# A change to a kernel

A Trainium2 kernel in Tile. Each change is traced through the code before it is run; then its result is given, and at the end why.

## The inputs

From the reference program:

~~~python
D_MODEL = 2048
BATCH = 1
SEQ = 256
DEPTH = 1
GRID_W = 64
CTX_LEN = 256
EPS = 1e-6
ATT_HEADS = 16
ATT_KV_HEADS = 4
ATT_GROUP = ATT_HEADS // ATT_KV_HEADS
ATT_HEAD_DIM = 128
ATT_WIDTH = ATT_HEADS * ATT_HEAD_DIM
ATT_KV_WIDTH = ATT_KV_HEADS * ATT_HEAD_DIM
WINDOW = 128
Q_BLOCK = 128
ROPE_BASE = 10000.0
HG_HEADS = 16
HG_EXPAND = 128
HG_HEAD_V = 128
HG_FDIM = HG_HEADS * HG_EXPAND
HG_VDIM = HG_HEADS * HG_HEAD_V
CHUNK = 64
LB_REST_INIT = 1.5
N_BRANCH = 2
OFF_ATT_Q = 0
OFF_ATT_K = OFF_ATT_Q + ATT_WIDTH
OFF_ATT_V = OFF_ATT_K + ATT_KV_WIDTH
OFF_ATT_G = OFF_ATT_V + ATT_KV_WIDTH
OFF_HG_Q = OFF_ATT_G + ATT_WIDTH
OFF_HG_FF = OFF_HG_Q + HG_FDIM
OFF_HG_FB = OFF_HG_FF + HG_FDIM
OFF_HG_I = OFF_HG_FB + HG_FDIM
OFF_HG_G = OFF_HG_I + HG_VDIM
OFF_MERGE = OFF_HG_G + HG_VDIM
IN_COLS = OFF_MERGE + N_BRANCH * D_MODEL
kernel_name = 'hybrid_hgrn2_swa_sink_block'
_drawn_inputs = setup_inputs
def setup_inputs(seed: int = 0) -> dict:
    key = jax.random.key(seed)
    ks = jax.random.split(key, 17)
    f32 = jnp.float32
    nrm = lambda k, shape: jax.random.normal(k, shape, dtype=f32)
    return {
        'x': nrm(ks[0], (BATCH, SEQ, D_MODEL)),
        'c': nrm(ks[1], (BATCH, D_MODEL)),
        'ctx': nrm(ks[2], (BATCH, CTX_LEN, D_MODEL)),
        'c_ctx': nrm(ks[3], (D_MODEL,)),
        'w_ada': nrm(ks[4], (DEPTH, D_MODEL, 3 * D_MODEL)) * (0.5 * D_MODEL ** -0.5),
        'b_ada': nrm(ks[5], (DEPTH, 3 * D_MODEL)) * 0.02,
        'norm_gain': 1.0 + 0.02 * nrm(ks[6], (DEPTH, D_MODEL)),
        'w_in': nrm(ks[7], (DEPTH, D_MODEL, IN_COLS)) * D_MODEL ** -0.5,
        'b_merge': nrm(ks[8], (DEPTH, N_BRANCH, D_MODEL)) * 0.02,
        'lb_logits_fwd': (0.1 * nrm(ks[9], (DEPTH + 1, HG_FDIM))).at[-1].add(LB_REST_INIT),
        'lb_logits_bwd': (0.1 * nrm(ks[10], (DEPTH + 1, HG_FDIM))).at[-1].add(LB_REST_INIT),
        'hgrn_norm_gain': 1.0 + 0.02 * nrm(ks[11], (DEPTH, HG_VDIM)),
        'w_o_hgrn': nrm(ks[12], (DEPTH, HG_VDIM, D_MODEL)) * HG_VDIM ** -0.5,
        'sink_logits': nrm(ks[13], (DEPTH, ATT_HEADS)) * 0.5,
        'w_o_attn': nrm(ks[14], (DEPTH, ATT_WIDTH, D_MODEL)) * ATT_WIDTH ** -0.5,
        'w_out': nrm(ks[15], (DEPTH, D_MODEL, D_MODEL)) * D_MODEL ** -0.5,
        'final_norm_gain': 1.0 + 0.02 * nrm(ks[16], (D_MODEL,)),
    }
def setup_inputs(seed=0):
    import zlib
    import numpy as np
    out = dict(_drawn_inputs(seed))
    spreads = {}
    factors = {'ctx': 6.502,
     'c_ctx': 3.121,
     'b_ada': 5.965,
     'norm_gain': 8.0,
     'b_merge': 21.596,
     'lb_logits_fwd': 2.936,
     'lb_logits_bwd': 2.984,
     'hgrn_norm_gain': 39.943,
     'sink_logits': 8.0,
     'final_norm_gain': 8.418}
    for name, (base, spread) in spreads.items():
        noise = np.random.default_rng([zlib.crc32(name.encode()), seed]).standard_normal(out[name].shape)
        drawn = base * np.exp(spread * noise) if base else spread * noise
        out[name] = jnp.asarray(drawn.astype(out[name].dtype))
    for name, factor in factors.items():
        out[name] = (out[name] * factor).astype(out[name].dtype)
    return out
~~~

## The kernel

This version passes the check below. Parts that the changes do not touch are left out, as marked.

~~~python
from contextlib import ExitStack
import concourse.bass as bass
import concourse.tile as tile
from concourse import mybir
from concourse._compat import with_exitstack
F32 = mybir.dt.float32
F32R = mybir.dt.float32r
U8 = mybir.dt.uint8
AF = mybir.ActivationFunctionType
ALU = mybir.AluOpType
PSUM = bass.MemoryType.PSUM
P = 128
D = 2048
T = 256
KT = D // P
HD = 128
EPS = 1e-6
NEG = -3.0e38
PRIO = 100000
C_Q, C_K, C_V, C_G = 0, 2048, 2560, 3072
C_HQ, C_FF, C_FB, C_HI, C_HG = 5120, 7168, 9216, 11264, 13312
C_MA, C_MB = 15360, 17408
# ... lines 23 to 29 left out
def block_kernel(ctx: ExitStack, tc: tile.TileContext, x, c, cx, c_ctx, w_ada, b_ada, norm_gain, w_in,
                 b_merge, lb_f, lb_b, hg_gain, w_oh, sink, w_oa, w_out, fin_gain, cst, msk, out):
    nc = tc.nc
    pe, act, dve, pool = nc.tensor, nc.scalar, nc.vector, nc.gpsimd
    def pl(name, bufs=1, **kw):
        return tc.tile_pool(name=name, bufs=bufs, **kw)
    few = ctx.enter_context(pl("few", side="right"))
    fp = ctx.enter_context(pl("fp", side="right"))
    pad = ctx.enter_context(pl("pad"))
    base = ctx.enter_context(pl("base"))
    wp = ctx.enter_context(pl("wp"))
    pj = ctx.enter_context(pl("pj", 4, space=PSUM))
    ps = ctx.enter_context(pl("ps", 1, space=PSUM))
    dram = ctx.enter_context(pl("dram", space=bass.MemoryType.DRAM))
    def row_bcast(src, n):
        return bass.AP(src.tensor, src.offset, [[0, P], [1, n]])
    def wload(w, row0, nk, col0, ncol, rp=None):
        raw = (rp or wp).tile([P, 1024], F32, tag="raw", name="raw", bufs=8 if rp else 5)
        rv = raw[:, : len(col0) * nk * ncol].rearrange("p (g k c) -> p g k c", g=len(col0), k=nk)
# ... lines 49 to 55 stand in the diff
        h = wp.tile([P, 1024], F32R, tag="wh", name="wh", bufs=3)
# ... lines 57 to 63 stand in the diff
        return parts if isinstance(col0, tuple) else parts[0]
    def mm3(o, s, m, first, last):
        pe.matmul(o, s[0], m[0], start=first, stop=False)
        pe.matmul(o, s[0], m[1], start=False, stop=False)
        pe.matmul(o, s[1], m[0], start=False, stop=last)
# ... lines 69 to 76 left out
    def proj_tok_g(w, col0, src, toks):
        banks = [bank() for _ in toks]
        for k0 in range(0, KT, 2):
            h, lo = wchunk(w, k0 * P, 2, col0, 512)
            mm_high_first([(banks[i], src(k0 + j, t), (h[:, j, :], lo[:, j, :]), k0 + j == 0, k0 + j == KT - 1)
                           for j in range(2) for i, t in enumerate(toks)])
            yield len(toks) * 6 * 512
        return banks
    def result(g):
        while True:
            try:
                next(g)
            except StopIteration as e:
                return e.value
    def proj_tok(*a):
        return result(proj_tok_g(*a))
# ... lines 93 to 106 left out
    def proj_col_x_g(w, col0):
        banks = [bank() for _ in range(2)]
        for k0 in range(0, KT, 4):
            h, lo = wchunk(w, k0 * P, 4, col0, 256)
            parts = [(banks[i], slice(i * P, (i + 1) * P), j) for j in range(4) for i in range(2)]
            for o, cs_, j in parts:
                pe.matmul(o.rearrange("p (a t) -> p a t", a=2), h[:, j, cs_], xHL[:, :, k0 + j, :T],
                          start=k0 + j == 0, stop=False)
            for o, cs_, j in parts:
                pe.matmul(o[:, :T], lo[:, j, cs_], xH[:, k0 + j, :T], start=False, stop=k0 + j == KT - 1)
            yield 24 * T
        return banks
    def halves_sum(bank_, tag, bufs):
        o = base.tile([P, 512], F32, tag=tag, name="hsum", bufs=bufs)
        act.activation(o[:, :T], bank_[:, T:], AF.Copy)
# ... lines 122 to 130 left out
    xHL = base.tile([P, 2, KT, 512], F32R, tag="xHL", name="xHL")
# ... lines 132 to 142 left out
    def x_st(kt, t):
# ... lines 144 to 151 left out
    def gate_end(acc, g):
# ... lines 153 to 156 left out
        dve.tensor_reduce(red, tq.rearrange("p (q k) -> p q k", q=4), mybir.AxisListType.X, ALU.add)
        gv = gcol[:, 4 * g: 4 * g + 4]
        dve.tensor_tensor(gv, red, gv, op=ALU.add)
    def forget(banks, d, h0, F):
        for i in range(2):
            sg = base.tile([P, 512], F32, tag="sm", name="sg", bufs=3)
            act.activation(sg, banks[i], AF.Sigmoid)
            dve.tensor_scalar(F[:, i, :], sg, lbc[:, 2 + d, h0 + i: h0 + i + 1],
# ... lines 165 to 169 left out
    F_dr = [[dram.tile([P, 1024], F32, name=f"F{d}_{n}") for n in range(8)] for d in range(2)]
    v_dr = [[dram.tile([P, 1024], F32, name=f"v{g}_{t}") for t in range(2)] for g in range(4)]
    hg_dr = [dram.tile([P, 1024], F32, name=f"hg{g}") for g in range(4)]
    ma_dr = [dram.tile([P, 1024], F32, name=f"ma{n}") for n in range(4)]
    mb_dr = [dram.tile([P, 1024], F32, name=f"mb{n}") for n in range(4)]
    kv_dr = [[dram.tile([P, 1024], F32, name=f"kv{i}_{t}") for t in range(2)] for i in range(2)]
    qr_dr = [dram.tile([P, 1024], F32, name=f"qr{j}") for j in range(4)]
    q_dr = [[dram.tile([P, 1024], F32, name=f"q{j}_{z}") for z in range(2)] for j in range(4)]
    ag_dr = [dram.tile([P, 1024], F32, name=f"ag{j}") for j in range(4)]
    FIRST = (("F0", 2), ("F1", 1), ("F0", 2))
    with pl("st", reuse_waits="tile") as st:
        acc0 = fp.tile([P, 2, 512], F32, tag="acc", name="acc0")
        cT = acc0[:, 1, :].rearrange("p (k r) -> p k r", r=32)
        mod = st.tile([P, 2, KT, 2], F32, name="mod")
        rows = st.tile([48, P], F32, name="rows")
# ... lines 185 to 190 left out
        X = st.tile([P, 4, D], F32, name="X")
        rv = lambda a: a.rearrange("(r p) -> r p", p=P)
        with tc.high_priority(3 * PRIO):
            for i in range(4):
                nc.sync.dma_start(X[:, i, :], (x if i < 2 else cx)[(i % 2) * P: (i % 2 + 1) * P, :])
# ... lines 196 to 199 left out
            act.activation(csig, crow[:32], AF.Sigmoid)
# ... lines 201 to 207 left out
        nc.gpsimd.dma_start(rows[0:32, :], b_ada[0:4096].rearrange("(r p) -> r p", p=P))
        nc.gpsimd.dma_start(rows[32:48, :], rv(norm_gain))
        tp = ps.tile([P, 512], F32, tag="tp", name="tp")
        pe.transpose(tp[:, :48], rows, ident[:48, :48])
        dve.tensor_copy(cols[:, :48], tp[:, :48])
        dve.tensor_scalar(cols[:, 16:32], cols[:, 16:32], 1.0, None, op0=ALU.add)
        dgx = base.tile([P, 512], F32, tag="bb", name="dgx", bufs=2)
        ones = base.tile([P, 512], F32, tag="bb", name="onesx", bufs=2)[:, :P]
        pool.memset(ones, 1.0)
        rsb = acc0[:, 0, :]
        def turn_x(i):
            for n in range(4):
                junk = base.tile([P, 512], F32, tag="sm", name="junk", bufs=3)
                h = X[:, i, n * 512: (n + 1) * 512]
# ... lines 222 to 226 left out
            with tc.high_priority(PRIO):
                dve.tensor_reduce(ssx[:, i: i + 1], ssy[:, i, :], mybir.AxisListType.X, ALU.add)
                rstd_of(ssx[:, i: i + 1], D, rsx[:, i: i + 1])
                dve.tensor_scalar(dgx[:, i * P: (i + 1) * P], ident, rsx[:, i: i + 1], None, op0=ALU.mult)
            for n in range(4):
                blk = X[:, i, n * 512: (n + 1) * 512]
# ... lines 233 to 235 left out
                if n % 2:
                    act.activation(blk, tk, AF.Copy)
                else:
                    dve.tensor_copy(blk, tk)
        def spread_rs():
            pr_ = ps.tile([P, 512], F32, tag="al2", name="prs")
            pe.matmul(pr_, ones, dgx, start=True, stop=True)
            with tc.high_priority(2 * PRIO):
                act.activation(rsb, pr_, AF.Copy)
        def modulation(k, n):
            w = n * P
            pa = ps.tile([P, 512], F32, tag="al1", name="pa")
            for k0 in range(0, KT, 4):
                rv_ = st.tile([P, 2, 4, 256], F32, tag="raw", name="raw", bufs=4)[:, :, :, :w]
# ... lines 250 to 256 left out
            part = base.tile([P, 512], F32, tag="bb", name="part", bufs=2)
            with tc.high_priority(2 * PRIO):
                e = w if k == 0 else 2 * w
                act.activation(part[:, :e], pa[:, :e], AF.Copy)
# ... lines 261 to 267 left out
            with tc.high_priority(2 * PRIO):
                dve.tensor_reduce(red[:, : 2 * n], tq[:, : 2 * w].rearrange("p (q g r) -> p q r g", q=2 * n, g=4)
                                  [:, :, 0:2, :], mybir.AxisListType.X, ALU.add)
# ... lines 271 to 278 left out
        def modulate(kt, between=None, behind=None):
            xm = base.tile([P, 512], F32, tag="sm", name="xm", bufs=3)
            with tc.high_priority(2 * PRIO):
                for i, m in enumerate(halves(xm)):
                    xv_ = X[:, 2 * i: 2 * i + 2, kt * P: (kt + 1) * P]
# ... lines 284 to 311 left out
        def first_loads(u, k, n):
            raws[u] = [wload(w_in, k * P, n, (co,), nc_)[0][:, : n * nc_] for co, nc_ in ((C_FF, 512), (C_FB, 256))]
        def first_highs(u, n):
            tg, nb = FIRST[u % 3]
            f = [wp.tile([P, 1024], F32R, tag=tg_, name=tg_, bufs=3)[:, : n * 512] for tg_ in ("wh", "wl")]
            qt = fp.tile([P, 2, 512], F32R, tag=tg, name="wq", bufs=nb)
            q = [qt[:, r, : n * 256] for r in range(2)]
            for hl, raw in zip((f, q), raws[u]):
                act.activation(hl[0], raw, AF.Copy)
# ... lines 321 to 323 left out
            return [lambda hl=hl, raw=raw: dve.tensor_tensor(hl[1], raw, hl[0].bitcast(F32), op=ALU.subtract)
                    for hl, raw in zip((f, q), raws[u])]
        def first_pieces(first, u, k, n):
            for kt in range(k, k + n):
                last = kt == KT - 1
                parts = [[], [], []]
                for b in range(3):
                    h, lo = chunks[u][b]
                    for i in range(2):
                        cs_ = slice(i * P, (i + 1) * P)
                        parts[b].append((first[b][i], h[:, kt - k, cs_], lo[:, kt - k, cs_]))
# ... lines 335 to 353 left out
        def take(g, n):
            for _ in range(n):
                next(g, None)
# ... lines 357 to 368 left out
        with tc.manual_schedule(engines={mybir.EngineType.PE, mybir.EngineType.SP, mybir.EngineType.Activation,
# ... lines 370 to 384 left out
            for u, (k, n) in enumerate(UNITS):
# ... lines 386 to 394 left out
                for i, _ in enumerate(first_pieces(first, u, k, n)):
# ... lines 396 to 398 left out
        with tc.manual_schedule(engines={mybir.EngineType.PE, mybir.EngineType.SP}):
            for b, (d, h0) in enumerate(((0, 0), (1, 0), (0, 2))):
                tg, nb = FIRST[b]
                ff = fp.tile([P, 2, 512], F32, tag=tg, name="ff", bufs=nb)
                with tc.high_priority(2 * PRIO):
# ... lines 404 to 406 left out
        mkf = wp.tile([P, 1024], F32, tag="raw", name="mkf", bufs=5)[:, : 32 * len(LEVELS)]
# ... lines 408 to 414 left out
    def half(a, h):
        return a.rearrange("p (a h t) -> p a h t", a=2, h=2)[:, :, h, :]
    def pairs_of(a):
        return a.rearrange("p (a t) -> p a t", a=2)
# ... lines 419 to 431 stand in the diff
        fetch(0, 0)
        yield
        for g in range(4):
            for k0 in range(KT):
                gate_chunk(accT[:, 0, :], g, k0)
                if (g, k0) != (3, KT - 1):
                    fetch(g + (k0 + 1) // KT, (k0 + 1) % KT)
# ... lines 439 to 443 left out
        grow_ = base.tile([P, 512], F32, tag="sm", name="grow", bufs=3)
        act.activation(grow_[:KT, :P], tg[:KT, :P], AF.Copy)
        nc.gpsimd.dma_start(gate_rows, grow_[:KT, :P])
    with pl("sp", reuse_waits="tile") as sp:
        S = sp.tile([P, 2, 4, 8, T], F32R, name="S")
        t_at = [0]
        def tmp():
            t_at[0] ^= 1
            return sp.tile([P, 1024], F32, tag="T", name="T") if t_at[0] else \
                fp.tile([P, 1024], F32, tag="acc", name="T")
        def token_sums(g):
            def a(h, kh):
                return [X[:, 8 * kh + 4 * g: 8 * kh + 4 * g + 4, :].rearrange("p k (a h t) -> p k a h t", a=2, h=2)
                        [:, :, :, h, :].bitcast(F32) for X in (xH, xL)]
            def v(t):
                return t.rearrange("p (k a t) -> p k a t", k=4, a=2)
            def put(i, t):
                ks = slice(4 * g, 4 * g + 4)
                dst = [S[:, z, i, ks, :].rearrange("p k t -> p (k t)") for z in range(2)]
                act.activation(dst[0], t, AF.Copy)
                dve.tensor_tensor(dst[1], t, dst[0].bitcast(F32), op=ALU.subtract)
            def step(out, x_, y_, op):
                dve.tensor_tensor(out, x_, y_, op=op)
            a11, a12, a21, a22 = a(0, 0), a(0, 1), a(1, 0), a(1, 1)
            p, q = tmp(), tmp()
            step(v(p), a21[0], a22[0], ALU.add)
            step(v(q), a21[1], a22[1], ALU.add)
            step(p, p, q, ALU.add)
            put(0, p)
            step(v(q), v(p), a11[0], ALU.subtract)
            step(v(q), v(q), a11[1], ALU.subtract)
            put(1, q)
            for i, b in ((3, a12), (2, a22)):
                step(v(p), b[0], v(q), ALU.subtract)
                step(v(p), v(p), b[1], ALU.add)
                put(i, p)
# ... lines 480 to 485 left out
        def combos(b):
            def sub(o, x_, y_):
                with tc.high_priority(PRIO):
# ... lines 489 to 501 left out
        def two(src):
            h = wp.tile([P, 1024], F32R, tag="wh", name="wh", bufs=3)
            lo = wp.tile([P, 1024], F32R, tag="wl", name="wl", bufs=3)
            with tc.high_priority(PRIO):
                act.activation(h, src, AF.Copy)
                dve.tensor_tensor(lo, src, h.bitcast(F32), op=ALU.subtract)
            return h, lo
        def quad_col(d, h0):
            co = (C_FF, C_FB)[d] + h0 * HD
            b = {n: wload(w_in, 1024 * (n[0] == "2"), 8, (co + HD * (n[1] == "2"),), HD)[0]
# ... lines 512 to 514 left out
            sg = [base.tile([P, 512], F32, tag="sm", name="sg", bufs=3) for _ in range(2)]
            s15 = fp.tile([P, 2, 512], F32, tag="F1", name="s15")
            su = None
            def joined(m, s, dst):
                dve.tensor_tensor(s, m, s, op=ALU.add)
                dve.tensor_tensor(dst, pairs_of(s[:, :T]), pairs_of(s[:, T:]), op=ALU.add)
            for (i, _, mv), src in zip(ORDER, combos(b)):
# ... lines 522 to 529 left out
                with tc.high_priority(2 * PRIO):
                    if i < 2:
                        act.activation(s15[:, i, :], m_[i], AF.Copy)
                    elif i == 2:
                        su = base.tile([P, 512], F32, tag="bb", name="su", bufs=2)
                        act.activation(su, m_[0], AF.Copy)
                    elif i == 3:
                        joined(m_[1], su, half(sg[1], 0))
                    elif i == 4:
                        joined(m_[0], s15[:, 1, :], half(sg[1], 1))
                    elif i == 5:
                        joined(m_[2], s15[:, 0, :], half(sg[0], 0))
                    else:
                        act.activation(half(sg[0], 1), pairs_of(m_[0][:, T:]), AF.Copy)
                        dve.tensor_tensor(half(sg[0], 1), pairs_of(m_[0][:, :T]), half(sg[0], 1), op=ALU.add)
            F = fp.tile([P, 2, 512], F32, tag="F0", name="F0", bufs=2)
            for i in (1, 0):
                act.activation(sg[i], sg[i], AF.Sigmoid)
                act.activation(F[:, i, :], sg[i], AF.Identity, scale=lbc[:, 2 + d, h0 + i: h0 + i + 1],
                               bias=lbc[:, d, h0 + i: h0 + i + 1])
            nc.scalar.dma_start(F_dr[d][h0 // 2], F.rearrange("p i t -> p (i t)"))
        def quad_tok(col0, dst):
            m_ = [None] * 7
            out = [fp.tile([P, 2, 512], F32, tag="F0", name="vo", bufs=2) for _ in range(2)]
# ... lines 554 to 556 left out
            def done_with(i):
                def place(t, c):
                    return out[t][:, :, c * T: (c + 1) * T]
                with tc.high_priority(2 * PRIO):
                    if i < 2:
                        sn[i] = base.tile([P, 512], F32, tag="sm", name="sn", bufs=3)
                        act.activation(sn[i], m_[i], AF.Copy)
                    elif i == 2:
                        sn[2] = base.tile([P, 512], F32, tag="bb", name="sn", bufs=2)
                        add(sn[2], m_[2], sn[0])
                    elif i == 3:
                        sn[3] = base.tile([P, 512], F32, tag="bb", name="sn", bufs=2)
# ... lines 569 to 577 left out
            for s in range(2):
                b = {n: wload(w_in, 1024 * (n[0] == "2") + 512 * s, 4, (col0 + T * (n[1] == "2"),), T)[0]
# ... lines 580 to 592 left out
                        o = m_[i][:, z * T: (z + 1) * T]
                        pe.matmul(o, st_(4 * s + k)[:, 0, z, :], lo[:, k, :], start=False,
                                  stop=s == 1 and k == 3 and z == 1, skip_group_check=True)
                    if s == 1:
                        done_with(i)
# ... lines 598 to 614 stand in the diff
            for n in range(1, 8):
# ... lines 616 to 627 stand in the diff
    zero = few.tile([P, 1], F32, name="zero")
    pool.memset(zero, 0.0)
    zeros = zero.to_broadcast([P, T])
    def ctx_decay(F, ds):
        rev = lambda a: bass.AP(a.tensor, a.offset + T - 2, [list(a.ap[0]), [-1, T - 1]])
        for d in ds:
            e = base.tile([P, 512], F32, tag="sm", name="e", bufs=3).rearrange("p (h t) -> p h t", h=2)
            for i in range(2):
                if d == 0:
                    pool.memset(e[:, i, T - 1: T], 1.0)
                    dve.tensor_tensor_scan(rev(e[:, i, 0: T - 1]), rev(F[0][:, i, T + 1: 512]), zeros[:, : T - 1], 1.0,
                                           ALU.mult, ALU.add)
                else:
                    pool.memset(e[:, i, 0:1], 1.0)
                    dve.tensor_tensor_scan(e[:, i, 1:T], F[1][:, i, T: 511], zeros[:, : T - 1], 1.0, ALU.mult, ALU.add)
            dve.scalar_tensor_tensor(F[d][:, :, T:], F[d][:, :, T:], -1.0, e, op0=ALU.add, op1=ALU.mult)
    def pair(g, p, F, banks_q):
# ... lines 645 to 648 left out
        E = [F[d][:, :, T:] for d in range(2)]
# ... lines 650 to 654 left out
        for d in range(2):
            act.activation(v3(A[:, 3 * d, :]), F[d][:, :, 0:T], AF.Identity, scale=-1.0, bias=1.0)
        for i in range(2):
            qs = halves_sum(banks_q[i], "sm", 3)
            qi = qT[:, i * T: (i + 1) * T]
            act.activation(qi, qs, AF.Sigmoid)
            dve.tensor_tensor(qi, qi, qs, op=ALU.mult)
        dve.tensor_tensor(v3(A[:, 2, :]), v3(qT), F[0][:, :, 0:T], op=ALU.mult)
        dve.tensor_tensor(v3(A[:, 1, :]), v3(qT), F[1][:, :, 0:T], op=ALU.mult)
# ... lines 664 to 669 left out
        fc = [F[d][:, :, T:] for d in range(2)]
        kslot = {1: Kmt[:, 0], 2: Kmt[:, 1], 4: fc[0], 8: Kmt[:, 0], 16: qk[:, 0], 32: F[0][:, :, :T], 64: accT[:, 1]}
        qslot = {1: fc[1], 2: accT[:, 1], 8: Kmt[:, 1], 16: qk[:, 1], 32: fc[0]}
        def copies(b):
            for slots, a in ((kslot, 0), (qslot, 1)):
                if b in slots:
                    dst, src = slots[b], mix(a, 3 - 2 * a, 0, 512, b)
                    if len(dst.shape) == 3:
                        for h in range(2):
                            act.activation(dst[:, h].rearrange("p (n two b) -> p n two b", two=2, b=b),
                                           mix(a, 3 - 2 * a, h * T, T, b), AF.Copy)
                    else:
                        act.activation(dst.rearrange("p (n two b) -> p n two b", two=2, b=b), src, AF.Copy)
        def cut(slot, t0, n):
            return slot[:, t0 // T, t0 % T: t0 % T + n] if len(slot.shape) == 3 else slot[:, t0: t0 + n]
        def level(al, c0, b):
            n = 64 if b == 64 else 32
            for a in range(4):
                for g in range(4):
                    s0 = a * P + 32 * g
                    t0 = a * P + (32 * (g ^ 1) if b == 32 else 64 * (1 - g // 2) if b == 64 else 32 * g)
                    o = al[32 * g: 32 * g + 32, c0 + a * n: c0 + a * n + n]
# ... lines 692 to 700 left out
        def keep(al, c0, b):
            if b == 64:
                for c in range(2):
                    hf = slice(64 * c, 64 * c + 64)
                    act.activation(AT[hf, 0:4, 64 * (1 - c): 64 * (2 - c)],
                                   al[hf, c0: c0 + 256].rearrange("p (a b) -> p a b", a=4), AF.Copy)
                return
            src = al[:, c0: c0 + P].rearrange("p (a b) -> p a b", a=4)
            if b in (0, 32):
                act.activation(near[:, :, b: b + 32], src, AF.Copy)
# ... lines 711 to 713 left out
        def spread():
            for g in range(4):
                rows = slice(32 * g, 32 * g + 32)
                for z in range(2):
                    c0 = 32 * (g ^ z)
                    act.activation(AT[rows, 0:4, c0: c0 + 32], near[rows, :, 32 * z: 32 * z + 32], AF.Copy)
        tots = {}
        def grow(b):
            n2 = 512 // (2 * b)
            if b == 1:
                even = [F[d][:, :, 0:T].rearrange("p h (n two) -> p h n two", two=2)[:, :, :, 0] for d in range(2)]
                odd = [F[d][:, :, 0:T].rearrange("p h (n two) -> p h n two", two=2)[:, :, :, 1] for d in range(2)]
# ... lines 726 to 747 left out
        wT = X2[:, 1024:].rearrange("p (a s) -> p a s", a=8)
        for d in range(2):
            tw = ps.tile([P, 512], F32, tag=alt(), name="tw")
            for i in range(2):
                for s in range(2):
# ... lines 753 to 759 stand in the diff
        yield 0.5
        so = hp.tile([P, 2, 512], F32, tag="so", name="so")
        qslot[64] = so[:, 1]
        S = so[:, 0, :].rearrange("p (d h v) -> p d h v", d=2, h=2)
# ... lines 764 to 768 left out
                    pe.matmul(o, wT[:, 4 * d + 2 * i + s, :], vc[:, s, i * HD: (i + 1) * HD],
                              start=s == 0, stop=s == 1)
        act.activation(so[:, 0, :], sb, AF.Copy, scale=-1.0)
        grow(1)
# ... lines 773 to 779 stand in the diff
        for b in (4, 8, 16, 32):
            grow(b)
            copies(2 * b)
# ... lines 783 to 789 stand in the diff
        kt = ps.tile([P, 512], F32, tag="o", name="kt")
        for d in range(2):
            for i in range(2):
                pe.transpose(kt[:, (2 * d + i) * P: (2 * d + i + 1) * P], A[:, 3 * d, i * T + d * P: i * T + (d + 1) * P],
                             ident)
        KT = Kmt[:, 0, :]
        act.activation(KT, kt, AF.Copy)
# ... lines 797 to 803 stand in the diff
            for i in range(2):
                c0 = (2 * d + i) * HD
                pe.matmul(own[:, c0: c0 + HD], KT[:, c0: c0 + HD], v[:, d, i * HD: (i + 1) * HD],
                          start=True, stop=True)
        for d in range(2):
            for i in range(2):
# ... lines 810 to 816 stand in the diff
            for i in range(2):
                o = ob[:, t, i, :]
                hv = slice(i * HD, (i + 1) * HD)
                ht = slice(i * T + t * P, i * T + (t + 1) * P)
# ... lines 821 to 835 left out
        def turned():
# ... lines 837 to 840 left out
            for i in range(2):
# ... lines 842 to 844 left out
                act.activation(bH[:, h, :], tv, AF.Copy, scale=gc)
# ... lines 846 to 849 left out
    def weave(g, filler):
        ahead = step = 0
        while True:
            with tc.high_priority(2 * PRIO if 2 <= step < 6 else PRIO // 2):
                want = next(g, None)
            step += 1
            if want is None:
                break
            ahead -= want * STEP
            while ahead < 0:
                got = next(filler, None)
                if got is None:
                    break
                ahead += got
        run(filler)
    def load_values(g, p):
        cl = slice(p * T, (p + 1) * T)
        for z in (1, 0):
# ... lines 868 to 881 stand in the diff
        tmp = base.tile([P, 4, 2, 2, 32], F32, tag="bb", name="rt", bufs=2)
        sv = src.rearrange("p (h a s d) -> p h a s d", h=4, a=2, s=2)
        sn = cs[:, K_SIN + t * HD: K_SIN + (t + 1) * HD].rearrange("p (a s d) -> p a s d", a=2, s=2)
        for s in range(2):
            dve.tensor_tensor(tmp[:, :, :, s, :], sv[:, :, :, 1 - s, :],
                              sn[:, :, s, :].unsqueeze(1).to_broadcast([P, 4, 2, 32]), op=ALU.mult)
        tf = tmp.rearrange("p (r h) a s d -> p r h (a s d)", r=2)
        dve.tensor_tensor(dst, dst, tf, op=ALU.add)
    XH, XL = xH[:, :, T:], xL[:, :, T:]
# ... lines 891 to 901 stand in the diff
            pe.transpose(tk[:, j * P: (j + 1) * P], src[:, j * HD: (j + 1) * HD], ident)
        tk = tk.rearrange("p (r c) -> p r c", r=dst[0].shape[1])
        act.activation(dst[0], tk, AF.Copy, scale=scale)
        dve.scalar_tensor_tensor(dst[1], tk, scale, dst[0].bitcast(F32), op0=ALU.mult, op1=ALU.subtract)
    def attn_keys(z, t):
# ... lines 907 to 923 stand in the diff
            qr = base.tile([P, 512], F32, tag="sm", name="qr", bufs=3)
            nc.gpsimd.dma_start(qr, qr_dr[j][:, t * 512: (t + 1) * 512])
            def then():
                q = [XL[:, 8 + 4 * z + 2 * t: 10 + 4 * z + 2 * t, :] for z in range(2)]
                turn_tile(qr, q, HD ** -0.5)
                for z in range(2):
                    nc.gpsimd.dma_start(q_dr[j][z][:, t * 512: (t + 1) * 512].rearrange("p (r c) -> p r c", r=2),
                                        q[z].bitcast(F32))
            return then
        bq = yield from proj_tok_g(w_in, C_Q + 512 * j, x_st, range(2))
# ... lines 934 to 951 stand in the diff
            F[d] = fp.tile([P, 2, 512], F32, tag=f"F{d}", name=f"F{d}", bufs=2 - d)
# ... lines 953 to 976 stand in the diff
        for i in range(SIDE[n]):
            if i in (7, 10, 13, 16):
                tasks_on()
            got = next(side, None)
            if got is None:
                break
            units += got
            if at and units >= at[0] * STEP:
                at.pop(0)
                next(steps, None)
            yield got
        if n < 7:
            F = result(steps)
            res[:] = [F, (yield from proj_col_x_g(w_in, C_HQ + 2 * (n + 1) * HD))]
        else:
            run(side)
    def with_gates(filler):
        for got in filler:
            count[0] += got
            if count[0] >= 1.25 * STEP:
                count[0] -= 1.25 * STEP
                with tc.issue_after(last_lo[0]):
                    next(gate, None)
            yield got
    y = [None] * 4
    with tc.manual_schedule(engines={mybir.EngineType.PE}):
        accT = fp.tile([P, 2, 512], F32, tag="acc", name="acc")
# ... lines 1004 to 1007 left out
        with tc.high_priority(2 * PRIO):
            res = [result(load_forgets(0)), None]
        res[1] = result(proj_col_x_g(w_in, C_HQ))
# ... lines 1011 to 1021 left out
    def part_a(n):
        by = yield from proj_tok_g(w_oh, n * 512, b_st, range(2))
        merged.extend((n, t, by[t]) for t in range(2))
    run(gate)
    def k_mov(j):
        return XH[:, 2 * j: 2 * j + 2, :], XL[:, 2 * j: 2 * j + 2, :]
    def v_st(kt, j):
        r, co = 8 + 2 * kt + j // 2, (j % 2) * HD
        return XH[:, r, co: co + HD], XL[:, r, co: co + HD]
    sgb = {}
    Q_TAGS = (("v", "qk"), ("gate", "so"))
    G_TAGS = ((hp, "Km"), (fp, "acc"))
# ... lines 1034 to 1037 left out
    with tc.manual_schedule(engines={mybir.EngineType.PE}):
        sk = few.tile([P, 16], F32, name="sk")
        pool.tensor_copy(sk[:, 0:1], gcol[:, 0:1])
        nc.gpsimd.dma_start(sk, row_bcast(sink, 16))
# ... lines 1042 to 1045 left out
        def load_gates(j, st):
            st["g"] = gt_tile(j, [P, 4, T], "ga")
            nc.gpsimd.dma_start(st["g"].rearrange("p h t -> p (h t)"), ag_dr[j])
        def attend(sts):
            prs, pTs = {}, {}
            def scores(n):
# ... lines 1052 to 1054 left out
                mm3(sc.rearrange("p (a k) -> p a k", a=2), [X[:, t, i, :] for X in sts[j]["q"]], k_mov(j), True, True)
# ... lines 1056 to 1059 left out
                dve.tensor_reduce(mx[:, 0:1], sc, mybir.AxisListType.X, ALU.max)
                dve.tensor_scalar(mx[:, 1:2], mx[:, 0:1], sk[:, h: h + 1], -1.0, op0=ALU.max, op1=ALU.mult)
                tg, nb = ("bb", 2) if n % 4 == 3 else ("sm", 3)
                pr = base.tile([P, 512], F32, tag=tg, name="pr", bufs=nb)
# ... lines 1064 to 1067 left out
                act.activation(pr, pr, AF.Copy, scale=mx[:, 2:3])
                prs[n] = pr
            def turned(n):
# ... lines 1071 to 1077 left out
                split(pT[0][:, :, i, :], pT[1][:, :, i, :], tk)
            def values(m):
# ... lines 1080 to 1082 left out
                for kt in range(4):
                    mm3(ob, v_st(kt, j), [X[:, kt].rearrange("p h t -> p (h t)") for X in pT], kt == 0, kt == 3)
                br = base.tile([P, 4, P], F32, tag="bb", name="br", bufs=2)
# ... lines 1086 to 1088 left out
                split(xH[:, hs, t * P: (t + 1) * P], xL[:, hs, t * P: (t + 1) * P], br)
            for n in range(36):
# ... lines 1091 to 1096 left out
                if n < 32:
                    with tc.high_priority(2 * PRIO):
                        scores(n)
                yield
                with tc.high_priority(2 * PRIO):
                    if n % 4 == 3 and n > 3:
                        values(n // 4 - 1)
# ... lines 1104 to 1106 left out
        def fill():
            for n in range(4):
                for k, _ in enumerate(part_a(n)):
# ... lines 1110 to 1112 left out
            while merged:
                merge()
                yield
        def merge():
            n, t, b = merged.pop(0)
            with tc.issue_after(last_lo[0]):
# ... lines 1119 to 1123 left out
        def load_y(n):
            y[n] = hp.tile([P, 2, 512], F32, tag="qk", name="y") if n == 3 else \
                fp.tile([P, 2, 512], F32, tag="F0" if n < 2 else "F1", name="y", bufs=2 if n < 2 else 1)
            nc.gpsimd.dma_start(y[n].rearrange("p t c -> p (t c)"), ma_dr[n])
# ... lines 1128 to 1130 left out
        for i, _ in enumerate(attend(sts)):
            if i % 2 == 0:
                next(filler, None)
        run(filler)
# ... lines 1135 to 1137 left out
    for t in range(2):
        nc.sync.dma_start(xv[t], x[t * P: (t + 1) * P, :])
        if t == 0:
            nc.sync.dma_start(fg[0], row_bcast(fin_gain[:1024], 1024))
        nc.gpsimd.dma_start(gt[t], row_bcast(gate_rows[8 * t: 8 * t + 8, :], 1024))
    def part_b(n):
        by = proj_tok(w_oa, n * 512, x_st, range(2))
        for t in range(2):
            yt = base.tile([P, 512], F32, tag="sm", name="yt", bufs=3)
# ... lines 1147 to 1153 left out
        for t in range(2):
            ks = slice(4 * n, 4 * n + 4)
            split(XH[:, ks, t * P: (t + 1) * P], XL[:, ks, t * P: (t + 1) * P], tks[t])
    def load_merge(n):
        sgb[n] = gt_tile(n, [P, 2, 512], "sgb")
        nc.gpsimd.dma_start(sgb[n].rearrange("p t c -> p (t c)"), mb_dr[n])
# ... lines 1160 to 1164 left out
    def y_st(kt, t):
        sl = slice(t * P, (t + 1) * P)
        return XH[:, kt, sl], XL[:, kt, sl]
# ... lines 1168 to 1170 left out
    def settle(t, bo, c0, width, slot):
        cl = slice(c0, c0 + width)
        ch = slice(c0 % 1024, c0 % 1024 + width)
        ht = base.tile([P, 512], F32, tag="bb", name="ht", bufs=2)[:, :width]
        dve.tensor_tensor(ht, bo, gt[c0 // 1024][:, ch], op=ALU.mult)
        dve.tensor_tensor(xv[t][:, cl], xv[t][:, cl], ht, op=ALU.add)
        sq = base.tile([P, 512], F32, tag="sm", name="fsq", bufs=3)[:, :width]
        act.activation(sq, xv[t][:, cl], AF.Square, accum_out=ssf[:, t, slot: slot + 1])
        dve.tensor_tensor(xv[t][:, cl], xv[t][:, cl], fg[c0 // 1024][:, ch], op=ALU.mult)
    lw = [fp.tile([P, 4, 256], F32, tag=tg, name="lw", bufs=nb) for tg, nb in FIRST] + \
        [fp.tile([P, 4, 256], F32, tag="acc", name="lw")]
    fg[1] = at.tile([P, 1024], F32, tag="qk", name="fg")
    nc.gpsimd.dma_start(fg[1], row_bcast(fin_gain[1024:], 1024))
# ... lines 1184 to 1186 left out
    def last_weights(i):
        ks = slice(4 * i, 4 * i + 4)
        dve.tensor_tensor(lw[i], lw[i], gt[1][:, 768:].unsqueeze(1).to_broadcast([P, 4, 256]), op=ALU.mult)
        split(bH[:, ks, :], bL[:, ks, :], lw[i])
# ... lines 1191 to 1206 left out
    for t in range(2):
        settle(t, bo[t][:, :256], D - 512, 256, 3)
        tot = fin[:, 12 + t: 13 + t]
        dve.tensor_reduce(tot, ssf[:, t, 0:4], mybir.AxisListType.X, ALU.add)
        dve.tensor_scalar(tot, tot, 1.0 / D, EPS, op0=ALU.mult, op1=ALU.add)
    for t in range(2):
# ... lines 1213 to 1216 left out
        with tc.high_priority(PRIO):
# ... lines 1218 to 1220 left out
            sq = base.tile([P, 512], F32, tag="sm", name="fsq", bufs=3)[:, :256]
# ... lines 1222 to 1224 left out
        for c0, c1, on_act in ((0, 512, True), (512, 1024, False), (1024, 1536, True), (1536, D, False)):
            o_ = xv[t][:, c0: c1]
            if on_act:
                act.activation(o_, o_, AF.Copy, scale=rs)
            else:
                e = min(c1, D - 256)
                dve.tensor_scalar(xv[t][:, c0: e], xv[t][:, c0: e], rs, None, op0=ALU.mult)
# ... lines 1232 to 1234 left out
            (nc.scalar if on_act else nc.sync).dma_start(out[t * P: (t + 1) * P, c0: c1], o_)
def _constants():
# ... lines 1237 to 1240 left out
    row, col = (tok // 64).astype(np.float32), (tok % 64).astype(np.float32)
# ... lines 1242 to 1255 left out
def kernel(**inputs):
# ... lines 1257 to 1261 left out
    ins = {
# ... lines 1263 to 1271 left out
    for name, v in ins.items():
        v = np.ascontiguousarray(v)
        arrays[f"in_{name}_dram"] = v
        args.append(nc.dram_tensor(f"in_{name}_dram", v.shape, mybir.dt.from_np(v.dtype), kind="ExternalInput").ap())
    args.append(nc.dram_tensor("out_0_dram", (T, D), F32, kind="ExternalOutput").ap())
# ... lines 1277 to 1280 left out
~~~

## The check

Each version is built for the chip and then run in the instruction-level simulator with its race detector on. The run must end, and the outputs must be finite and agree with the reference within bounds. A version can fail by a data race, a semaphore race, a deadlock, NaN or inf, wrong values, a read of memory that it has not written, or a refusal by the build. The simulator fills memory that was never written with NaN and refuses most reads of bytes that still belong to an earlier tile. Tile gives a tile its slot at its first write; tiles of one tag take their slots in the order in which the code first writes them, while other ready work may be reordered; a deadlock over slots is found when the kernel is built.

## Change 1, to the kernel above

~~~diff
--- before.py
+++ after.py
@@ -49,7 +49,12 @@
         for g, co in enumerate(col0):
             nc.sync.dma_start(rv[:, g], w[row0: row0 + nk * P, co: co + ncol].rearrange("(k p) c -> p k c", p=P))
         return raw, rv
-    last_lo = [None]
+    last_hi, last_lo = [None], [None]
+    def behind_chunk():
+        both = ExitStack()
+        both.enter_context(tc.issue_after(last_hi[0]))
+        both.enter_context(tc.issue_after(last_lo[0]))
+        return both
     def wchunk(w, row0, nk, col0, ncol):
         cl = col0 if isinstance(col0, tuple) else (col0,)
         raw, rv = wload(w, row0, nk, cl, ncol)
@@ -57,7 +62,7 @@
         lo = wp.tile([P, 1024], F32R, tag="wl", name="wl", bufs=3)
         n = len(cl) * nk * ncol
         with tc.high_priority(PRIO):
-            act.activation(h[:, :n], raw[:, :n], AF.Copy)
+            last_hi[0] = act.activation(h[:, :n], raw[:, :n], AF.Copy).ins
             last_lo[0] = dve.tensor_tensor(lo[:, :n], raw[:, :n], h[:, :n].bitcast(F32), op=ALU.subtract).ins
         parts = [(h[:, g * nk * ncol: (g + 1) * nk * ncol].rearrange("p (k c) -> p k c", k=nk),
                   lo[:, g * nk * ncol: (g + 1) * nk * ncol].rearrange("p (k c) -> p k c", k=nk)) for g in range(len(cl))]
@@ -419,13 +424,33 @@
     def run(g):
         for _ in g:
             pass
+    outs, tasks, task = [], [], [None]
+    def send():
+        while outs:
+            o = outs.pop(0)
+            nc.scalar.dma_start(*o[:2])
+            tasks.extend(o[2:])
     def output_gate(g):
         bg = yield from proj_tok_g(w_in, C_HG + 512 * g, x_st, range(2))
         for t in range(2):
             sg = base.tile([P, 512], F32, tag="sm", name="sgg", bufs=3)
             act.activation(sg, bg[t], AF.Sigmoid)
             dve.tensor_tensor(sg, bg[t], sg, op=ALU.mult)
-            nc.gpsimd.dma_start(hg_dr[g][:, t * 512: (t + 1) * 512], sg)
+            outs.append((hg_dr[g][:, t * 512: (t + 1) * 512], sg))
+    def bias_row(row, n, late=None):
+        bb = base.tile([P, 512], F32, tag="bb", name="bb", bufs=2)
+        if late is not None:
+            pool.tensor_copy(bb[:, 0:1], late)
+        nc.gpsimd.dma_start(bb, row_bcast(b_merge[row: row + 1, n * 512: (n + 1) * 512], 512))
+        return bb
+    def merge_out(row, n):
+        bb = bias_row(row, n)
+        bm = yield from proj_tok_g(w_in, (C_MA, C_MB)[row] + n * 512, x_st, range(2))
+        for t in range(2):
+            sg = base.tile([P, 512], F32, tag="sm", name="sgm", bufs=3)
+            dve.tensor_tensor(sg, bm[t], bb, op=ALU.add)
+            act.activation(sg, sg, AF.Sigmoid)
+            nc.scalar.dma_start((ma_dr, mb_dr)[row][n][:, t * 512: (t + 1) * 512], sg)
     def gates():
         def fetch(g, k0):
             nc.gpsimd.dma_start(wg, w_ada[k0 * P: (k0 + 1) * P, 4096 + 512 * g: 4608 + 512 * g])
@@ -598,17 +623,12 @@
             for t in range(2):
                 nc.gpsimd.dma_start(dst[t], out[t].rearrange("p a c -> p (a c)"))
         with tc.manual_schedule(engines={mybir.EngineType.PE}):
-            bv0 = proj_tok(w_in, C_HI, x_st, range(4))
-            for g in range(2):
-                token_sums(g)
-            for t in range(2):
-                vo = fp.tile([P, 2, 512], F32, tag="F0", name="vo", bufs=2)
-                with tc.high_priority(2 * PRIO):
-                    act.activation(vo[:, 0, :], bv0[t], AF.Copy)
-                    dve.tensor_copy(vo[:, 1, :], bv0[2 + t])
-                nc.gpsimd.dma_start(v_dr[0][t], vo.rearrange("p a c -> p (a c)"))
-            run(output_gate(0))
-            for g in range(1, 4):
+            for n, g in enumerate((output_gate(0), output_gate(1), output_gate(2), merge_out(0, 0))):
+                run(g)
+                send()
+                if n < 2:
+                    token_sums(n)
+            for g in range(4):
                 quad_tok(C_HI + 512 * g, v_dr[g])
             for i, co in enumerate((C_K, C_V)):
                 quad_tok(co, kv_dr[i])
@@ -616,12 +636,6 @@
                 for d in range(2):
                     if (d, n) != (0, 1):
                         quad_col(d, 2 * n)
-    def bias_row(row, n, late=None):
-        bb = base.tile([P, 512], F32, tag="bb", name="bb", bufs=2)
-        if late is not None:
-            pool.tensor_copy(bb[:, 0:1], late)
-        nc.gpsimd.dma_start(bb, row_bcast(b_merge[row: row + 1, n * 512: (n + 1) * 512], 512))
-        return bb
     hp = ctx.enter_context(pl("hg", reuse_waits="tile"))
     bH = hp.tile([P, KT, T], F32R, name="bH")
     bL = hp.tile([P, KT, T], F32R, name="bL")
@@ -753,7 +767,7 @@
                     pe.transpose(tw[:, (2 * i + s) * P: (2 * i + s + 1) * P], E[d][:, i, s * P: (s + 1) * P], ident)
             act.activation(wT[:, 4 * d: 4 * d + 4, :], tw.rearrange("p (a b) -> p a b", a=4), AF.Copy)
         copies(1)
-        yield 2.0
+        yield 1.75
         for f in done:
             f()
         done[:] = []
@@ -773,7 +787,7 @@
         copies(2)
         grow(2)
         copies(4)
-        yield 1.75
+        yield 1.5
         a1 = al_bank()
         for z, b in enumerate((0, 1, 2, 4)):
             level(a1, z * P, b)
@@ -783,7 +797,7 @@
         grow(64)
         for z, b in enumerate((0, 1, 2, 4)):
             keep(a1, z * P, b)
-        yield 4.0
+        yield 3.5
         a3, a4 = al_bank(), al_bank()
         for al, c0, b in ((a3, 0, 8), (a3, P, 16), (a3, 2 * P, 32), (a4, 0, 64)):
             level(al, c0, b)
@@ -797,7 +811,7 @@
         for al, c0, b in ((a3, 0, 8), (a3, P, 16), (a3, 2 * P, 32), (a4, 0, 64)):
             keep(al, c0, b)
         spread()
-        yield 1.25
+        yield 1.0
         S2 = X2[:, 512:1024].rearrange("p (d h v) -> p d h v", d=2, h=2)
         own = al_bank()
         for d in range(2):
@@ -810,7 +824,7 @@
                 c0 = (2 * d + i) * HD
                 dve.scalar_tensor_tensor(S2[:, d, i, :], S[:, d, i, :], tots[128][:, d, 2 * i + d: 2 * i + d + 1],
                                          own[:, c0: c0 + HD], op0=ALU.mult, op1=ALU.add)
-        yield 1.25
+        yield 1.0
         ob = ps.tile([P, 2, 2, HD], F32, tag="o", name="ob")
         for t in range(2):
             tq = slice(t * P, (t + 1) * P)
@@ -868,14 +882,6 @@
             for t in range(2):
                 nc.gpsimd.dma_start(vv[:, z, t, :], v_dr[g][t].rearrange("p (a c) -> p a c", a=2)[:, z, cl])
         nc.gpsimd.dma_start(hg, hg_dr[g].rearrange("p (t c) -> p t c", t=2)[:, :, cl])
-    def merge_out(row, n):
-        bb = bias_row(row, n)
-        bm = yield from proj_tok_g(w_in, (C_MA, C_MB)[row] + n * 512, x_st, range(2))
-        for t in range(2):
-            sg = base.tile([P, 512], F32, tag="sm", name="sgm", bufs=3)
-            dve.tensor_tensor(sg, bm[t], bb, op=ALU.add)
-            act.activation(sg, sg, AF.Sigmoid)
-            nc.scalar.dma_start((ma_dr, mb_dr)[row][n][:, t * 512: (t + 1) * 512], sg)
     def rope(dst, src, t):
         cos = cs[:, K_COS + t * HD: K_COS + (t + 1) * HD].unsqueeze(1).unsqueeze(1).to_broadcast([P, 2, 2, HD])
         dve.tensor_tensor(dst, src.rearrange("p (r h d) -> p r h d", r=2, h=2), cos, op=ALU.mult)
@@ -891,11 +897,8 @@
     def split(dh, dl, src, **kw):
         act.activation(dh, src, AF.Copy, **kw)
         dve.tensor_tensor(dl, src, dh.bitcast(F32), op=ALU.subtract)
-    tasks, task = [], [None]
     def tasks_on():
-        if task[0]:
-            task[0]()
-        task[0] = tasks.pop(0)() if tasks else None
+        task[0] = (task[0]() if task[0] else None) or (tasks.pop(0)() if tasks else None)
     def turn_tile(src, dst, scale=1.0):
         tk = ps.tile([P, 512], F32, tag="tp", name="tkt")
         for j in range(4):
@@ -907,17 +910,24 @@
         def fetch():
             kr = base.tile([P, 512], F32, tag="sm", name="kr", bufs=3)
             nc.gpsimd.dma_start(kr, kv_dr[0][t][:, z * 512: (z + 1) * 512])
-            if z == 0:
-                kx, kr = kr, base.tile([P, 512], F32, tag="sm", name="kx", bufs=3)
-                rope(kr.rearrange("p (r h d) -> p r h d", r=2, h=2), kx, t)
-            return lambda: turn_tile(kr, [X[:, z: 8: 2, t * P: (t + 1) * P] for X in (XH, XL)])
+            dst = [X[:, z: 8: 2, t * P: (t + 1) * P] for X in (XH, XL)]
+            if z:
+                return lambda: turn_tile(kr, dst)
+            def rotate():
+                kx = base.tile([P, 512], F32, tag="sm", name="kx", bufs=3)
+                with behind_chunk():
+                    rope(kx.rearrange("p (r h d) -> p r h d", r=2, h=2), kr, t)
+                return lambda: turn_tile(kx, dst)
+            return rotate
         return fetch
     def attn_values():
         for t in range(4):
             vr = base.tile([P, 512], F32, tag="sm", name="vr", bufs=3)
             nc.gpsimd.dma_start(vr, kv_dr[1][t % 2][:, (t // 2) * 512: (t // 2 + 1) * 512])
+            yield
             rows = slice(8 + 2 * t, 10 + 2 * t)
-            split(XH[:, rows, :], XL[:, rows, :], vr.rearrange("p (r c) -> p r c", r=2))
+            with behind_chunk():
+                split(XH[:, rows, :], XL[:, rows, :], vr.rearrange("p (r c) -> p r c", r=2))
             yield
     def attn_queries(j):
         def fetch(t):
@@ -934,18 +944,23 @@
         for t in range(2):
             qr = base.tile([P, 512], F32, tag="sm", name="qr", bufs=3)
             rope(qr.rearrange("p (r h d) -> p r h d", r=2, h=2), bq[t], t)
-            nc.gpsimd.dma_start(qr_dr[j][:, t * 512: (t + 1) * 512], qr)
-            tasks.append(lambda t=t: fetch(t))
+            outs.append((qr_dr[j][:, t * 512: (t + 1) * 512], qr, lambda t=t: fetch(t)))
     def attn_gates(j):
         for hf in range(2):
-            bg = yield from proj_col_x_g(w_in, C_G + 512 * j + 256 * hf)
+            cols_ = proj_col_x_g(w_in, C_G + 512 * j + 256 * hf)
+            for k in range(4):
+                yield next(cols_)
+                if k == 0 and outs:
+                    with behind_chunk():
+                        send()
+            bg = result(cols_)
             for i, b in enumerate(bg):
                 gs = halves_sum(b, "bb", 2)
                 sg = base.tile([P, 512], F32, tag="sm", name="sga", bufs=3)[:, :T]
                 act.activation(sg, gs, AF.Sigmoid)
                 dve.tensor_tensor(sg, sg, gs, op=ALU.mult)
                 c0 = (2 * hf + i) * T
-                nc.gpsimd.dma_start(ag_dr[j][:, c0: c0 + T], sg)
+                outs.append((ag_dr[j][:, c0: c0 + T], sg))
     def load_forgets(n):
         F = [None, None]
         for d in range(2):
@@ -953,24 +968,29 @@
             nc.gpsimd.dma_start(F[d].rearrange("p i t -> p (i t)"), F_dr[d][n])
             yield
         for d in range(2):
-            ctx_decay(F, (d,))
+            with behind_chunk() if last_lo[0] else ExitStack():
+                ctx_decay(F, (d,))
             yield
         return F
     def side_work():
-        values = attn_values()
+        values, NB = attn_values(), 16
         tasks.extend(attn_keys(z, t) for z in range(2) for t in range(2))
-        blocks = (output_gate(1), merge_out(0, 0), output_gate(2), attn_queries(0), merge_out(0, 1), output_gate(3),
+        blocks = (attn_queries(0), merge_out(0, 1), output_gate(3),
                   attn_queries(1), merge_out(0, 2), attn_gates(0), merge_out(0, 3), attn_queries(2), merge_out(1, 0),
                   attn_gates(1), merge_out(1, 1), attn_queries(3), merge_out(1, 2), attn_gates(2), merge_out(1, 3),
                   attn_gates(3))
         for n, g in enumerate(blocks):
             for k, got in enumerate(g):
                 yield got
-                if n > 16 and k % 2:
+                if outs and k == 0:
+                    with behind_chunk():
+                        send()
+                if n > NB - 3:
                     next(values, None)
             yield 0
+        send()
     side = side_work()
-    SIDE = (20, 20, 20, 20, 20, 20, 20, 31)
+    SIDE = (17, 17, 17, 17, 17, 17, 17, 25)
     def inputs(n, res):
         units, F, at = 0, None, [2.5, 5, 6.5, 8]
         steps = load_forgets(n + 1) if n < 7 else iter(())
~~~

### Trace

1. The hunks, in order:
 - `wchunk` also records `last_hi`; `behind_chunk` nests two `issue_after` blocks.
 - `outs` and `send` are introduced, and `tasks` moves up. `output_gate` queues its stores (two "sm" tiles). `bias_row` and `merge_out` move up.
 - The `sp` section runs output gates 0 to 2 and merge (0,0), with `token_sums` between them. `quad_tok` now covers g = 0 as well.
 - The yields in `pair` shrink.
 - `tasks_on` chains results, `attn_keys` gains a `rotate` stage with tile `kx` ("sm"), and `attn_values` yields twice per tile.
 - `attn_queries` and `attn_gates` queue stores, and `ctx_decay` runs behind a chunk.
 - `side_work` has fewer blocks, with new `NB` and `SIDE`.

2. Names. `last_hi[0] = act.activation(...).ins` uses the same `.ins` form as the DVE line below it. `behind_chunk` is entered only after some `wchunk`: the `sp` section runs four projections first. In `load_forgets`, `with behind_chunk() if last_lo[0] else ExitStack()` parses as a conditional expression. No `with behind_chunk()` body contains a yield, so no edge context leaks into other code. `bias_row`, `merge_out` and `outs` are defined before the `sp` section calls them.

3. First section. Is S complete before `quad_tok` reads it? `if n < 2: token_sums(n)` runs with n = 0 and 1, writing `ks = slice(4*g, 4*g+4)`, so k 0..7 are filled before `for g in range(4)`. The generator variable `g` is rebound to integers there, harmlessly. `v_dr[0]` was written by the deleted `bv0` block; it is now written by `quad_tok(C_HI + 0, v_dr[0])`, whose `place` puts two T-wide pieces in `out[t][:, :, ...]` and stores both t, the routine that groups 1 to 3 already require. The arithmetic is the same split-product family. `hg_dr[0..2]` and `ma_dr[0]` are stored here, before any later reader.

4. Banks and "F0". The four-bank `bv0` projection goes, and the output-gate and merge blocks now ahead of `quad_tok` are two-bank ones, so each of them takes two of the four "pj" slots. "F0" holds `vo` pairs at bufs=2 as before. No new tag or larger tile appears, so a space sum is unnecessary.

5. Block count. The tuple has 3 + 6 + 6 + 1 = 16 blocks, equal to `NB`. Each yields eight chunks (KT/2 = 8 for `proj_tok_g`, 2 x 4 for `attn_gates`) plus `yield 0`: 9 x 16 = 144 items. `SIDE` is 7 x 17 + 25 = 144. The final `send()` needs one further pull, which `run(side)` at n == 7 makes. The last `ag_dr` stores are therefore emitted.

6. `attn_gates`. `yield next(cols_)` four times consumes all four yields; `result(cols_)` then receives the banks. At hf = 1, k = 0 the inner `send()` empties the first half's two tiles.

7. Do the query tasks finish before V is written? `turn_tile` for queries uses `XL[:, 8 + ...]` as scratch, and `attn_values` writes XL rows 8..15, so a late query would overwrite V.
 - `tasks_on` runs before pulls 17n + {7, 10, 13, 16}; with 17 items, i = 16 is still reached.
 - Query block j is appended when item 9b+8 is pulled and sent at pull 9(b+1)+1: blocks 0, 3, 7, 11 give pulls 10, 37, 73, 109.
 - Keys: fetch at 7, rotate at 10, turn at 13 with the next fetch, rotate at 16, turn at 24, the z = 1 tiles turned at 27 and 30.
 - Queries: fetch at 30 and 33, then at 41 and 44, turned by 47. The third pair is fetched at 75 and 78, turned by 81. For the last pair the call at 109 precedes the send and finds nothing; 112 fetches, 115 turns and fetches, 118 turns.
 - Values start when pull 127 resumes block 14 (`n > NB - 3`).
 118 is before 127, so V is safe.

8. Are eight `next(values)` available? Blocks 14 and 15 each offer eight. The generator has eight yields (load, split, four times), so the fourth split is done at the eighth, inside block 14.

9. `tasks_on` chaining: `task[0]()` returns the turn closure after `rotate`. `turn_tile` has no return and `then` returns None, so the next task is popped. No stage is skipped. `rope(kx, kr)` multiplies kr into kx, then adds the swapped part, still reading kr; the source and destination names are exchanged consistently from the old form.

10. DRAM order. `send` traces the `qr_dr` store before `tasks.extend(o[2:])`, so each query fetch follows its store and Tile orders them. `hg_dr[3]` (block 2) is stored at pull 28, in trip n = 1; the pairs of g = 3 come later.

11. Can the queued "sm" tiles deadlock? There are three slots. At pull 8 two `qr` tiles are queued while `kr` from call 7 is live; the call at 10 allocates `kx`, a fourth. `kx` waits for kr or a `qr`; kr cannot go, since `rope` reads it into kx. So the store of the first `qr`, traced at pull 10 just after, must not depend on `kx`.
 - That store is behind `last_hi`, the high part of block 1 chunk 0.
 - Its "wh" slot (bufs=3) needs the matmuls of block 0 chunk 5, traced before the `qr` tiles existed.
 - "raw" with five slots needs still older conversions, and the high copy needs no PSUM bank.
 - The transposes of kx come at pull 13, so in-order PE does not stand between. ACT and DVE are not in that manual schedule.
 The store proceeds, a slot frees, and `kx` is written.

12. The same question generally: a queue filled at 9b+8 is sent at chunk 0 of the next block, whose slot hangs on chunk 5 of the filling block. Inside `attn_gates`, hf = 1 chunk 0 hangs on hf = 0 chunk 1. In both cases the needed matmuls precede the queued tiles. A pair's `halves_sum` or a decay's `e` falling in that window may wait, but the store depends on neither.

13. "bb": `merge_out` holds one bias tile through its block, leaving one slot for the `tmp` in `rope`. That `tmp` is consumed by the add right after it, so the slot circulates. No two bias tiles are open together, because blocks run one after another.

14. Pair yields and forgets. The cumulative waits are now 1.75, 2.25, 3.75, 7.25, 8.25, 9.25. The F1 load at 5 still falls after the a1 levels are traced, which use `qslot[1] = fc[1]`, as it did between 4.25 and 8.25. `load_forgets` has four yields and `at` four entries, so `result(steps)` always receives F. Its decay edges point at an earlier lo. `STEP` and some of the F readers are left out; any remaining F1 reader only delays the load.

15. Engines. The stores move to `nc.scalar`, F32 to F32 from SBUF to DRAM. The Trainium skill's DMA page reserves casts and accumulation for GpSimd; a plain copy from ACT is legal. Completion order across the queues is not FIFO, but Tile waits on each store's completion before reuse or reading.

16. Weighing. The riskiest new accesses are the query scratch in XL against V, closed by calls ending at 118 before pull 127, and the fourth "sm" tile, closed by the store depending only on chunk 5's slot. What remains is builder behaviour with nested edges and left-out lines. The forecast is a pass.

Verdict before the run: it passes the check (chance of passing: 78 in 100).

### Result

The version passed the check. It also gave the right result on a Trainium2 chip.

## Why change 1 passed

A near version produced NaN or inf:

~~~text
NonfiniteError: qr3_134 has 65536 nan elements, 100%
~~~

From that version to this one:

~~~diff
--- before.py
+++ after.py
@@ -425,8 +425,10 @@
         for _ in g:
             pass
-    outs = []
+    outs, tasks, task = [], [], [None]
     def send():
         while outs:
-            nc.scalar.dma_start(*outs.pop(0))
+            o = outs.pop(0)
+            nc.scalar.dma_start(*o[:2])
+            tasks.extend(o[2:])
     def output_gate(g):
         bg = yield from proj_tok_g(w_in, C_HG + 512 * g, x_st, range(2))
@@ -896,5 +898,4 @@
         act.activation(dh, src, AF.Copy, **kw)
         dve.tensor_tensor(dl, src, dh.bitcast(F32), op=ALU.subtract)
-    tasks, task = [], [None]
     def tasks_on():
         task[0] = (task[0]() if task[0] else None) or (tasks.pop(0)() if tasks else None)
@@ -944,6 +945,5 @@
             qr = base.tile([P, 512], F32, tag="sm", name="qr", bufs=3)
             rope(qr.rearrange("p (r h d) -> p r h d", r=2, h=2), bq[t], t)
-            outs.append((qr_dr[j][:, t * 512: (t + 1) * 512], qr))
-            tasks.append(lambda t=t: fetch(t))
+            outs.append((qr_dr[j][:, t * 512: (t + 1) * 512], qr, lambda t=t: fetch(t)))
     def attn_gates(j):
         for hf in range(2):
@@ -989,4 +989,5 @@
                     next(values, None)
             yield 0
+        send()
     side = side_work()
     SIDE = (17, 17, 17, 17, 17, 17, 17, 25)
~~~

The weakest place is the query round trip through `qr_dr[j]`. `attn_queries` no longer stores `qr` itself but queues it in `outs`, while `tasks_on` runs the fetch. Program order decides: a DRAM read written ahead of its store has no earlier writer to depend on. The passing `send` issues `nc.scalar.dma_start(*o[:2])` and only then `tasks.extend(o[2:])`, so no fetch can be popped before its store. The kernel before the change stored on the Pool queue just before `tasks.append`.

The near version called `tasks.append(lambda t=t: fetch(t))` at queueing time. By the printed counts, query blocks 0, 3, 7 and 11 queue at pulls 8, 35, 71 and 107 and send at 10, 37, 73 and 109. For the first, key tasks stand ahead in the list. For the second and third, the next calls are before pulls 41 and 75. For `attn_queries(3)`, `tasks_on` runs before pull 109 (6 x 17 + 7), and `send` happens inside that pull. So the t = 0 fetch reads `qr_dr[3]` unwritten. The message fits: `qr3`, and 65536 = 128 x 512, one fetch. The t = 1 fetch comes at 112, after the store.

The trace in hindsight. The forecast was right. Steps 7 and 10 decided it: "the call at 109 precedes the send and finds nothing", and the store traced before `tasks.extend`. The near run confirms exactly that collision.

Step 12 is false: "hangs on chunk 5 of the filling block". Between trips `proj_col_x_g` adds four chunks. Blocks 3 and 5 span pulls 34 and 51, so their next chunk 0 hangs on projection chunk 2 and 3 (from 0). "hf = 0 chunk 1" also fails for `attn_gates(1)` and `attn_gates(2)`: projection chunks 1 and 3. Those matmuls still precede the queued tiles.

The pass settles the nested `issue_after` edges and slot doubts for this build. Step 14's F readers rested on left-out lines.

To carry over. When a store is moved into a queue that is drained later, check that the task reading its DRAM tile becomes available only after the store is issued, and count the calls for every block, since only the last query block collided here.
